# A change to a kernel

A Trainium2 kernel in raw Bass. Each change is traced through the code before it is run; then its result is given, and at the end why.

## The inputs

From the reference program:

~~~python
D_MODEL = 1024
BATCH = 1
SEQ = 1024
DEPTH = 2
DEC_BATCH = 8
DEC_SEQ = 1
PAST_LEN = 8192
PAGE_SIZE = 128
N_EVEN = (DEPTH + 1) // 2
N_ODD = DEPTH // 2
POOL_WINDOWS = (2, 4, 8, 16)
N_POOL_GROUPS = len(POOL_WINDOWS)
D_POOL = D_MODEL
POOL_GROUP = D_POOL // N_POOL_GROUPS
POOL_BUF = max(POOL_WINDOWS) - 1
D_CONV = D_MODEL
CONV_K = 3
EVEN_IN = 2 * D_POOL + 4 * D_CONV
EVEN_MIX = D_POOL + D_CONV
SSM_EXPAND = 2
D_INNER = SSM_EXPAND * D_MODEL
SSM_HEAD_DIM = 64
SSM_HEADS = D_INNER // SSM_HEAD_DIM
SSM_GROUPS = 4
SSM_HEADS_PER_GROUP = SSM_HEADS // SSM_GROUPS
SSM_STATE = 128
SSM_CONV_K = 4
SSM_CONV_DIM = D_INNER + 2 * SSM_GROUPS * SSM_STATE
ODD_IN = D_INNER + SSM_CONV_DIM + SSM_HEADS
SSM_CHUNK = 128
N_MEM = 256
XA_HEADS = 4
XA_HEAD_DIM = D_MODEL // XA_HEADS
EPS = 1e-6
kernel_name = 'pool_conv_ssd_memxattn_decoder_step'
~~~

The reference program's inputs, by name, type and shape:

~~~text
x_prompt: float32 [1, 1024, 1024]
x_sample: float32 [8, 1, 1024]
mem_prompt: float32 [1, 256, 1024]
cache_mem_k: float32 [2, 8, 256, 4, 256]
cache_mem_v: float32 [2, 8, 256, 4, 256]
state_pool: float32 [1, 8, 15, 1024]
state_conv: float32 [1, 8, 2, 1024]
state_ssm_conv: float32 [1, 8, 3, 3072]
state_ssm: float32 [1, 8, 32, 64, 128]
norm_mix: float32 [2, 1024]
norm_xa: float32 [2, 1024]
norm_final: float32 [1024]
w_in_even: float32 [1, 1024, 6144]
pool_w: float32 [1, 4, 256, 256]
pool_scale: float32 [1, 1024]
conv_w: float32 [1, 3, 1024]
w_out_even: float32 [1, 2048, 1024]
w_in_odd: float32 [1, 1024, 5152]
ssm_conv_w: float32 [1, 4, 3072]
ssm_conv_b: float32 [1, 3072]
dt_bias: float32 [1, 32]
a_log: float32 [1, 32]
d_skip: float32 [1, 32]
ssm_norm: float32 [1, 2048]
w_out_odd: float32 [1, 2048, 1024]
w_xa_q: float32 [2, 1024, 1024]
w_xa_k: float32 [2, 1024, 1024]
w_xa_v: float32 [2, 1024, 1024]
w_xa_o: float32 [2, 1024, 1024]
~~~

## The kernel

This version passes the check below. Parts that the changes do not touch are left out, as marked.

~~~python
from contextlib import ExitStack, contextmanager
import numpy as np
import concourse.bass as bass
from concourse import mybir
F32 = mybir.dt.float32
F32R = mybir.dt.float32r
ALU = mybir.AluOpType
ACT = mybir.ActivationFunctionType
AX = mybir.AxisListType.X
ds = bass.ds
P = 128
D = 1024
KT = D // P
TP = 1024
NB = 8
T = TP + NB
NCH = 3
CH = T // NCH
TT = TP // P
NM = 256
MT = NM // P
HEADS, HD = 4, 256
POOL_BUF = 15
WINDOWS = (2, 4, 8, 16)
G, E, N = 4, 8, 128
D_INNER = 2048
CONV_DIM = D_INNER + 2 * G * N
DT_AT = D_INNER + CONV_DIM + G * E - P
XT = 4
EPS = 1e-6
NEG = -1e30
WARM = 16
PRM_MIX, PRM_XA, PRM_FIN, PRM_PSC, PRM_CW, PRM_SB, PRM_NW, PRM_SW = 0, 16, 32, 40, 48, 72, 96, 112
PRM_N = 208
C_ID, C_TRI, C_MASK, C_INV, C_ONE, C_N = 0, 128, 256, 768, 832, 834
def constants():
    c = np.zeros((P, C_N), np.float32)
    s, l = np.arange(P)[:, None], np.arange(P)[None, :]
    c[:, C_ID:C_ID + P] = s == l
    c[:, C_TRI:C_TRI + P] = s <= l
    for i in range(4):
        c[:, C_MASK + i * P:C_MASK + (i + 1) * P] = np.where(s <= l, 0.0, NEG)
    for g, w in enumerate(WINDOWS):
        c[:, C_INV + 16 * g:C_INV + 16 * g + 16] = w / np.minimum(np.arange(16) + 1, w)
    c[:, C_ONE] = 1.0
    c[:, C_ONE + 1] = EPS
    return c
class Tally:
    def __init__(self):
        self.slot = [0, 0]
        self.result = 0
        self.taken = [0, 0]
        self.turn = 0
        self.made = [0, 0, 0]
    def unit(self):
        s = self.turn
        self.turn = 1 - s
        self.slot[s] += 1
        self.made[0] += 1
        return s, self.slot[s]
    def next(self, a):
        self.result += 1
        self.taken[a] += 1
        self.made[1 + a] += 1
        return a, self.result, self.taken[a]
# ... lines 66 to 79 left out
        self.taken = [v + n * r for v, r in zip(was[2], results)]
def build(nc, ins, outs, scratch):
    ctx = ExitStack()
    with ctx:
        def sb(name, shape, dt=F32):
            return ctx.enter_context(nc.sbuf_tensor(name, shape, dt))
        def sem(name):
            return ctx.enter_context(nc.semaphore(name))
# ... lines 88 to 103 left out
            def __init__(self, at):
                self.at = at
            def __call__(self, name, shape, dt=F32):
                t = nc.alloc_sbuf_tensor_at(name, shape, dt, offset=self.at)
                self.at += -(-int(np.prod(shape[1:])) * 4 // 32) * 32
                assert self.at <= work_end, name
                return t
# ... lines 111 to 170 left out
        sp = a("sp", [P, NM])
# ... lines 172 to 216 left out
        S = a("S", [P, 512])
        s_out = y_nat
        aend = a("aend", [P, E])
        te = a("te", [P, E])
        toe = a("toe", [P, E])
        cdec = a("cdec", [P, E])
        st = a("st", [P, 2, 2, XT, N])
        bcs = a("bcs", [P, 2, 2, N])
        xd = a("xd", [P, XT, NB])
        yss = a("yss", [P, XT, NB])
        a = Area(xb_at)
        dt_rows = a("dt_rows", [P, 9 * P])
        dtx = a("dtx", [P, 9, 32])
        dte = a("dte", [P, 9, 32])
        dtl = a("dtl", [P, 9, 32])
        bias_bc = a("bias_bc", [P, 3, 32])
        sc_rows = a("sc_rows", [P, CONV_DIM])
        a = Area(work)
        y_out = a("y_out", [P, 2, D])
        acc = [ctx.enter_context(nc.psum_tensor(f"acc{i}", [P, NCH * 512], F32)) for i in range(2)]
        M0 = ctx.enter_context(nc.psum_tensor("M0", [P, 512], F32))
        M1 = ctx.enter_context(nc.psum_tensor("M1", [P, 512], F32))
        MS = [M0, M1]
        def a3(s):
            return acc[s][:, :].rearrange("p (n c) -> p n c", c=512)[:, :, 0:CH]
        def t3(ap):
            return ap.rearrange("p (n c) -> p n c", c=CH)
        ident_r, tri_r, mask_r = table[:, C_ID:C_ID + P], table[:, C_TRI:C_TRI + P], table[:, C_MASK:C_MASK + 512]
        ident, tri = ident_r.bitcast(F32), tri_r.bitcast(F32)
        one = cst[:, C_ONE - C_INV:C_ONE - C_INV + 1]
        eps = cst[:, C_ONE - C_INV + 1:C_ONE - C_INV + 2]
        w_loaded = [sem("w_loaded0"), sem("w_loaded1")]
        w_hi_done = sem("w_hi_done")
        w_split = [sem("w_split0"), sem("w_split1")]
        w_used = [sem("w_used0"), sem("w_used1")]
        result = sem("result")
        moved = [sem("moved0"), sem("moved1")]
# ... lines 254 to 346 left out
        tables = sem("tables")
        tapped = sem("tapped")
        te_ready = sem("te_ready")
        toe_ready = sem("toe_ready")
        v_loaded = sem("v_loaded")
        x_loaded = [sem("x_loaded0"), sem("x_loaded1")]
        x_turned = sem("x_turned")
        xd_ready = sem("xd_ready")
        xde_ready = sem("xde_ready")
        xdt_ready = sem("xdt_ready")
        xy_ready = sem("xy_ready")
        y_back = sem("y_back")
        y_hi_ready = sem("y_hi_ready")
        y_ready = sem("y_ready")
        y_ready2 = sem("y_ready2")
        y_stored = [sem("y_stored0"), sem("y_stored1")]
        y_turned = sem("y_turned")
        ydiag_done = sem("ydiag_done")
        yn_ready = sem("yn_ready")
        ynat_ready = sem("ynat_ready")
        yoff_done = sem("yoff_done")
        yz_ready = sem("yz_ready")
        zeroed = sem("zeroed")
        rows_copied = sem("rows_copied")
        sq1_ready = sem("sq1_ready")
        sq1_added = sem("sq1_added")
        summed = sem("summed")
        root_ready = sem("root_ready")
        rstd_ready = sem("rstd_ready")
        so_ready = sem("so_ready")
        so_turned = sem("so_turned")
        def scales_at(n_th):
            return n_th if n_th <= 3 else n_th + G
        block = ctx.enter_context(nc.Block())
        @block.sync
        def _(sp):
            t = Tally()
            def load(src, kb):
                s, n = t.unit()
                if not isinstance(n, int) or n > 1:
                    sp.wait_ge(w_split[s], n - 1)
                sp.dma_start(w_raw[:, s].rearrange("p (k n) -> p k n", k=kb), src).then_inc(w_loaded[s], 16)
            def columns(w, at):
                load(w.rearrange("(k p) n -> p k n", p=P)[:, :, ds(at, P)], KT)
            def out_rows(w, chunk, kb):
                wide = 1024 // kb
                for i in range(D // wide):
                    load(w.rearrange("(k p) n -> p k n", p=P)[:, ds(chunk * kb, kb), i * wide:(i + 1) * wide], kb)
# ... lines 395 to 427 left out
            def cross(l):
                wq, wo = ins["w_xa_q"][l], ins["w_xa_o"][l]
                columns(wq, 0)
                columns(wq, P)
                with t.loop(sp, 0, HEADS - 1, 4, (6, 4)) as h:
                    columns(wq, (h + 1) * HD)
                    columns(wq, (h + 1) * HD + P)
                    out_rows(wo, h, 2)
                out_rows(wo, HEADS - 1, 2)
# ... lines 437 to 454 left out
                def conv_col(part, i):
                    columns(we, part * D + g * 256 + i * P)
# ... lines 457 to 467 left out
            def state_load(g, q):
                for b in range(2):
                    sp.dma_start(st[:, q % 2, b], st_in[2 * q + b, :, ds(XT * g, XT), :]).then_inc(st_loaded[q % 2], 16)
            def state_store(g, q):
                sp.wait_ge(st_new, NB // 2 * g + q + 1)
                for b in range(2):
                    sp.dma_start(st_to[2 * q + b, :, ds(XT * g, XT), :], st[:, q % 2, b]).then_inc(st_stored[q % 2], 16)
# ... lines 475 to 489 left out
                        columns(wi, g * 512 + (q + 2) * P)
                    elif not last:
                        columns(wi, D_INNER + D_INNER + (q - 2) * 512 + (g + 1) * P)
                out_rows(wo, g, 4)
            columns(wi, DT_AT)
            columns(wi, 2 * D_INNER)
            columns(wi, 2 * D_INNER + 512)
            with t.loop(sp, 0, G - 1, 14, (10, 9)) as g:
                ssm_units(g, False)
            ssm_units(G - 1, True)
            cross(1)
            for i in range(TT + 1):
                rows = P if i < TT else NB
                sp.wait_ge(y_ready, i + 1)
                dst = outs["y_prompt"][0, i * P:(i + 1) * P, :] if i < TT else outs["y_sample"].rearrange("b s d -> (b s) d")
                sp.dma_start(dst, y_out[0:rows, i % 2, :]).then_inc(y_stored[i % 2], 16)
            for q in range(2):
                sp.wait_ge(y_stored[q], 16 * ((TT + 2 - q) // 2))
                sp.wait_ge(st_stored[q], 64 * G + 1)
        @block.gpsimd
        def _(pool):
            t = Tally()
            zcol = zero[:, 0:1]
            def split_to(raw_ap, hi, lo, width, done):
                pool.tensor_tensor(hi, raw_ap, zcol.to_broadcast([P, width]), ALU.add).then_inc(w_hi_done, 1)
                halves[0] += 1
                pool.wait_ge(w_hi_done, halves[0])
                pool.tensor_tensor(lo, raw_ap, hi.bitcast(F32), ALU.subtract).then_inc(done, 1)
            halves = [0]
            @contextmanager
            def loop(lo, hi, units, results, splits):
                was = halves[0]
                with t.loop(pool, lo, hi, units, results) as i:
                    halves[0] = was + (i - lo if lo else i) * splits
                    yield i
                halves[0] = was + (hi - lo) * splits
            def split(count=1):
                for _ in range(count):
                    s, n = t.unit()
                    pool.wait_ge(w_loaded[s], 16 * n)
                    pool.wait_ge(w_used[s], n)
                    split_to(w_raw[:, s, :], w_hi[:, s, :], w_lo[:, s, :], 1024, w_split[s])
            def cross(l):
                def memory(h):
                    pool.wait_ge(kv_loaded, 32 * (HEADS * l + h + 1))
                    pool.wait_ge(attended, HEADS * l + h + 1)
                    for i in range(2):
                        split_to(kv_raw[:, i, :], kv_hi[:, i, :], kv_lo[:, i, :], 512, kv_split)
                split(2)
                memory(0)
                with loop(0, HEADS - 1, 4, (6, 4), 6) as h:
                    split(3)
                    memory(h + 1)
                    split()
                split(2)
# ... lines 545 to 549 left out
            def pool_group(g, first):
                split(2)
                pool.wait_ge(pw_loaded, 16 * (g + 1))
                pool.wait_ge(pw_used, g + 1)
                split_to(pw_raw[:, :], pw_hi[:, :], pw_lo[:, :], 512, pw_split)
                split(2 if first else 4)
# ... lines 556 to 594 left out
        def _(pe):
            t = Tally()
            ALL = ds(0, T)
            def three(w_h, w_l, m_h, m_l):
                return ((w_h, m_h), (w_h, m_l), (w_l, m_h))
            def take(extra=None):
                s, n = t.unit()
                pe.wait_ge(w_split[s], n)
                marks = [w_used[1 - s]] + ([extra] if extra is not None else [])
                return s, marks
            def begin(a):
                a, r, k = t.next(a)
                pe.wait_ge(moved[a], k)
                return a
            def mark(ins, marks):
                if marks:
                    ins.then_inc(marks.pop(0), 1)
            def project(a, extra=None, wait_k=None):
                s, marks = take(extra)
                begin(a)
                project_part(a, s, marks, range(KT), wait_k)
            def project_part(a, s, marks, ks, wait_k=None):
                for k in ks:
                    if wait_k is not None:
                        pe.wait_ge(lo_ready, wait_k + k + 1)
                    w = slice(k * P, (k + 1) * P)
                    for j, (wt, mv) in enumerate(three(w_hi, w_lo, h_hi, h_lo)):
                        for n in range(NCH):
# ... lines 623 to 626 left out
                            else:
                                mark(ins, marks)
            def out_project(kb, hi, lo, first=None, sets=(0, 1), by_tile=None):
                wide = 1024 // kb
                if first is not None:
                    pe.wait_ge(*first)
                m = 0
                for i in range(D // wide):
                    s, marks = take()
                    for j in range(wide // P):
                        a = begin(sets[m % 2])
                        m += 1
                        for k in range(kb):
# ... lines 640 to 642 left out
                            for q, (wt, mv) in enumerate(three(w_hi, w_lo, hi, lo)):
                                for n in range(NCH):
                                    ins = pe.matmul(acc[a][:, n * 512:n * 512 + CH], wt[:, s, at:at + P],
                                                    mv[:, k, n * CH:(n + 1) * CH],
                                                    start=(k == 0 and q == 0), stop=(k == kb - 1 and q == 2))
                                    if k == kb - 1 and q == 2 and n == NCH - 1:
                                        ins.then_inc(result, 1)
                                    else:
                                        mark(ins, marks)
            def all_moved(a):
                pe.wait_ge(moved[a], t.taken[a] + 1)
            def token_sums(src, into):
                for i in range(TT + 1):
                    rows = P if i < TT else NB
                    ins = pe.matmul(into[0:rows, i:i + 1], src[:, i * P:i * P + rows], one, start=True, stop=True)
                ins.then_inc(summed, 1)
            def spread_scales(n_all, a):
                a = begin(a)
                pe.wait_ge(rstd_ready, n_all)
                for i in range(TT + 1):
                    rows = P if i < TT else NB
                    ins = pe.matmul(acc[a][:, i * P:i * P + rows], rstd[0:rows, i:i + 1].to_broadcast([rows, P]),
                                    ident[0:rows, 0:rows], start=True, stop=True)
                ins.then_inc(result, 1)
            def norm(n_th, rows=None):
                pe.wait_ge(sq_added, 7 * (n_th - 1))
                token_sums(sq_sum, M0)
                if rows:
                    rows_out(rows)
                spread_scales(scales_at(n_th), 0)
            def project_pair(sets, extra=None, wait_k=None):
                s0, marks0 = take(extra)
                begin(sets[0])
                project_part(sets[0], s0, marks0, (0,), wait_k)
                s1, marks1 = take()
                begin(sets[1])
                project_part(sets[1], s1, [], (0,))
                for k in range(1, KT):
                    project_part(sets[0], s0, [], (k,), wait_k)
                    project_part(sets[1], s1, marks1 if k == KT - 1 else [], (k,))
            pe.wait_ge(tables, 16 * 9)
            pe.wait_ge(table_r, 2)
            begin(0)
            pe.transpose(acc[0][:, 0:112], p_in[0:112, 0, :], ident[0:112, 0:112]).then_inc(w_used[0], 1)
            pe.transpose(acc[0][:, 112:208], p_in[0:96, 1, :], ident[0:96, 0:96]).then_inc(result, 1)
            def rows_in(i, n, rows, a):
                pe.wait_ge(x_loaded[i], 16 * n)
                begin(a)
                for k in range(KT):
                    ins = pe.transpose(acc[a][:, k * P:k * P + rows], x_in[0:rows, i, k * P:(k + 1) * P], ident[0:rows, 0:rows])
                ins.then_inc(result, 1)
# ... lines 694 to 699 left out
            def state_rows(src, rows, lo, a):
                begin(a)
                for i in range(lo, lo + 8):
                    ins = pe.transpose(acc[a][:, (i - lo) * P:(i - lo) * P + rows], src[0:rows, i * P:(i + 1) * P],
                                       ident[0:rows, 0:rows])
                ins.then_inc(result, 1)
# ... lines 706 to 713 left out
            def memory_tile(a):
                s, marks = take()
                begin(a)
                for k in range(KT):
                    w = slice(k * P, (k + 1) * P)
                    for j, (wt, mv) in enumerate(three(w_hi, w_lo, m_hi, m_lo)):
                        ins = pe.matmul(acc[a][:, 0:NM], wt[:, s, w], mv[:, k, :],
                                        start=(k == 0 and j == 0), stop=(k == KT - 1 and j == 2))
                        mark(ins, marks)
                ins.then_inc(result, 1)
            def memory_rows(s, n):
                all_moved(s)
                pe.wait_ge(kv_nat, n)
                for i in range(MT):
                    ins = pe.transpose(MS[s][:, i * P:(i + 1) * P], kt_out[:, s, i * P:(i + 1) * P], ident)
                ins.then_inc(kv_turned, 1)
# ... lines 730 to 770 left out
            def rows_out(parts):
                begin(1)
                for n, (src, width, lo) in enumerate(parts):
                    for i in range(KT):
                        ins = pe.matmul(acc[1][32 * n:32 * n + width, i * P:(i + 1) * P], src[:, lo + i, :], ident,
                                        start=True, stop=True)
                ins.then_inc(result, 1)
            def attention(l, h, last):
# ... lines 779 to 781 left out
                unit = [0]
                def queries(i, ks, extra=None):
                    if last:
                        return
                    marks = []
                    if ks[0] == 0:
                        unit[0], marks = take()
                        begin(0)
                    if extra is not None:
                        marks = [extra]
                    project_part(0, unit[0], marks, ks)
                def spread(r):
                    if r >= 2:
                        pe.wait_ge(qbc_ready, 4 * n + r - 1)
                    for b in range(2):
                        for k in range(2):
                            at = b * HD + k * P
                            for j, src in enumerate((q_hi, q_lo)):
                                ins = pe.matmul(MS[r % 2][:, at:at + P],
                                                src[:, k, TP + 2 * r + b:TP + 2 * r + b + 1].to_broadcast([P, P]), ident_r,
                                                start=(j == 0), stop=(j == 1))
                    ins.then_inc(qbc_done, 1)
                def scores(i):
                    if i >= 2:
                        pe.wait_ge(exped, 8 * n + i - 1)
                    else:
                        pe.wait_ge(qbc_ready, 4 * n + 3 + i)
                    for k in range(2):
                        for j, (a, b) in enumerate(three(q_hi, q_lo, kv_hi, kv_lo)):
                            ins = pe.matmul(MS[i % 2][:, 0:NM], a[:, k, i * P:(i + 1) * P], b[:, 0, k * NM:(k + 1) * NM],
                                            start=(k == 0 and j == 0), stop=(k == 1 and j == 2))
                    ins.then_inc(scored, 1)
                def turn(i):
                    pe.wait_ge(prob_ready, 8 * n + i + 1)
                    if i >= 2:
                        pe.wait_ge(pt_ready, 8 * n + i - 1)
                    for j in range(MT):
                        ins = pe.transpose(turned[i % 2][:, j * P:(j + 1) * P], prob[:, i % 2, j * P:(j + 1) * P], ident)
                    ins.then_inc(prob_turned, 1)
                def mix(half, k):
                    pe.wait_ge(pt_ready, 8 * n + 4 * half + 4)
                    if half or k:
                        pe.wait_ge(mixed_out, 4 * n + 2 * half + k)
                    for m in range(MT):
                        for j, (a, b) in enumerate(three(kv_hi, kv_lo, pt_hi, pt_lo)):
                            at = m * HD + k * P
                            ins = pe.matmul(mixed, a[:, 1, at:at + P], b[:, m, :],
                                            start=(m == 0 and j == 0), stop=(m == 1 and j == 2))
                    ins.then_inc(mix_done, 1)
# ... lines 831 to 880 left out
            def cross(l, n_th, rows):
                norm(n_th, rows)
                project_pair((0, 1), attended, KT * (n_th - 1))
                with t.loop(pe, 0, HEADS - 1, 4, (6, 4)) as h:
                    attention(l, h, False)
                attention(l, HEADS - 1, True)
# ... lines 887 to 900 left out
            pe.wait_ge(dta_ready, 1)
            pe.matmul(M1[:, 0:256], tri, dta[:, 0:TT, :].rearrange("p c h -> p (c h)"), start=True, stop=True).then_inc(acs_done, 1)
            for j, src in enumerate((dt_all, dta)):
                for i in range(16):
# ... lines 905 to 911 left out
            def ssm_group(g, last):
                def first_stage(c):
# ... lines 914 to 940 left out
                    pe.wait_ge(s_ready, 9 * g + c + 1)
                    pe.matmul(acc[1][:, 1024:1536], bc[:, 1, cs], S[:, :], start=True, stop=True).then_inc(yoff_done, 1)
                def second_stage(c):
                    n = 8 * g + c + 1
                    pe.wait_ge(mm_ready, n)
                    pe.wait_ge(xdt_ready, n)
                    for e in range(E):
                        ins = pe.matmul(acc[1][:, e * 64:(e + 1) * 64], dec[:, e, :], xdt[:, e * 64:(e + 1) * 64],
                                        start=True, stop=True)
                    ins.then_inc(ydiag_done, 1)
                    pe.wait_ge(xde_ready, n)
                    pe.wait_ge(bnat_ready, n)
                    pe.matmul(acc[1][:, 512:1024], b_nat[:, :], xde[:, :], start=True, stop=True).then_inc(s_done, 1)
                def third_stage(c):
                    n = 8 * g + c + 1
                    pe.wait_ge(ynat_ready, n)
                    for i in range(XT):
                        ins = pe.transpose(M0[:, i * P:(i + 1) * P], y_nat[:, i * P:(i + 1) * P], ident)
                    ins.then_inc(y_turned, 1)
                def sample_spread(q):
                    pe.wait_ge(y_back, 8 * g + 2 * q + 1)
                    for j in range(2):
                        for b in range(2):
                            at = (2 * j + b) * P
                            ins = pe.matmul(M0[:, at:at + P], bc[:, j, TP + 2 * q + b:TP + 2 * q + b + 1].to_broadcast([P, P]),
                                            ident, start=True, stop=True)
                    ins.then_inc(bc_spread, 1)
# ... lines 968 to 1011 left out
            for i in range(TT + 1):
# ... lines 1013 to 1016 left out
                else:
                    a, _, _ = t.next(i % 2 ^ 1)
                    pe.wait_ge(y_ready, i - 1)
                for k in range(KT):
                    ins = pe.transpose(acc[a][0:rows, k * P:(k + 1) * P], x[:, k, i * P:i * P + rows], ident)
                ins.then_inc(result, 1)
        @block.scalar
        def _(act):
            t = Tally()
            def copy(out, in_, done):
                return act.activation(out, in_, ACT.Copy).then_inc(done, 1)
            def root(bank, n_all, n):
                act.wait_ge(summed, n_all)
                act.activation(sd[:, 0:TT], bank[:, 0:TT], ACT.Sqrt, bias=eps, scale=1.0 / n).then_inc(root_ready, 1)
                act.activation(sd[0:NB, TT:TT + 1], bank[0:NB, TT:TT + 1], ACT.Sqrt, bias=eps[0:NB], scale=1.0 / n)\
                    .then_inc(root_ready, 1)
            def scales_in(where, dst):
                a, r, _ = where
                act.wait_ge(result, r)
                copy(dst[:, :], acc[a][:, 0:T], moved[a])
# ... lines 1037 to 1061 left out
            def hi_half(s, n):
                act.wait_ge(w_loaded[s], 16 * n)
                act.wait_ge(w_used[s], n)
                copy(w_hi[:, s, :], w_raw[:, s, :], mw_hi_done)
            def memory_pair(row, i, first, keys, n, last=False):
                for s in range(2):
                    a, r, _ = t.next(s)
                    act.wait_ge(result, r)
                    if not first:
                        act.wait_ge(kt_stored[s], row)
                    copy(kt_out[:, s, :], acc[a][:, 0:NM], moved[a])
                    if keys is not None:
                        act.wait_ge(moved[a], t.taken[a] + 1)
                        act.dma_start(keys[ds(2 * i + s, 1)].rearrange("a p m -> (a p) m"), kt_out[:, s, :]).then_inc(kt_stored[s], 16)
                    if not last:
                        hi_half(s, n + 2)
            hi_half(0, 1)
            hi_half(1, 1)
            for l in range(2):
                keys = scratch[l].rearrange("(j p) m -> j p m", p=P)
                if l == 0:
                    memory_pair(0, 0, True, keys, 0)
                with t.loop(act, 1 - l, 4, 2, (1, 1)) as i:
                    memory_pair(64 * l + 16 * i if l == 0 else 64 + 16 * i, i, False, keys, 8 * l + i)
                with t.loop(act, 0, 4 - l, 2, (1, 1)) as i:
                    memory_pair(64 * (l + 1), i, False, None, 8 * l + 4 + i)
                if l:
                    memory_pair(128, 3, False, None, 15, True)
                for j, name in enumerate(("mem_k", "mem_v")):
                    act.wait_ge(kv_nat, 16 * l + 8 * j + 9)
                    act.dma_start(outs[name][l, 0].rearrange("(m p) h d -> p m (h d)", p=P), kv_nat_sb[:, j]).then_inc(kv_stored[j], 16)
            def hi_halves(n_th):
                for j in range(KT):
                    act.wait_ge(h32_ready, 8 * (n_th - 1) + j + 1)
                    copy(h_hi[:, j, :], h32[:, j % 2, :], hi_ready)
            def norm(n_th, waits, split=True, before=None):
                for j in range(KT):
                    if waits:
                        act.wait_ge(*waits[j])
                    if j >= 2:
                        act.wait_ge(sq_added, 7 * (n_th - 2) + j - 1)
                    act.activation(sq[:, j % 2, :], x[:, j, :], ACT.Square).then_inc(sq_ready, 1)
                root(M0, scales_at(n_th), D)
                if before:
                    before()
                scales_in(t.next(0), sq_sum)
                if split:
                    hi_halves(n_th)
            def out_chunk():
                for m in range(KT):
                    t.next(m % 2)
            def x_tiles():
                base = [t.taken[0] - 4, t.taken[1] - 4]
                return [(moved[j % 2], base[j % 2] + j // 2 + 2) for j in range(KT)]
            hi_halves(1)
            for s in range(2):
                act.wait_ge(kt_stored[s], 128)
                act.wait_ge(kv_stored[s], 32)
            def pool_group(g, first):
                for i in range(2):
                    a, r, _ = t.next(i)
                    act.wait_ge(result, r)
                    if not first:
# ... lines 1125 to 1134 left out
                for i in range(2):
                    t.next(i)
                    act.wait_ge(moved[i], t.taken[i] + 1)
                    copy(y_hi[:, i, :], y32[:, :], y_hi_ready)
            pool_group(0, True)
# ... lines 1140 to 1160 left out
            out_chunk()
            waits = x_tiles()
            def rows_from(parts):
                a, r, _ = t.next(1)
                act.wait_ge(result, r)
                for n, (width, _) in enumerate(parts):
                    q = slice(32 * n, 32 * n + width)
                    copy(row_out[q, :], acc[a][q, 0:D], moved[a] if n == len(parts) - 1 else rows_copied)
                act.wait_ge(moved[a], t.taken[a] + 1)
                for n, (_, dsts) in enumerate(parts):
                    for dst, lo, hi in dsts:
                        act.dma_start(dst, row_out[32 * n + lo:32 * n + hi, :]).then_inc(stored, 16)
            def mixer_rows():
                rows_from(((23, ((outs["pool_prompt"][0, 0], 0, 15), (outs["pool_sample"][0, :, 14, :], 15, 23))),
                           (10, ((outs["conv_prompt"][0, 0], 0, 2), (outs["conv_sample"][0, :, 1, :], 2, 10)))))
            def cross(l, n_th, waits, rows):
                norm(n_th, waits, before=rows)
                act.wait_ge(stored, 16 * (7 if l == 0 else 13))
                kt = scratch[l].rearrange("(a p) m -> p a m", p=P)
                vn = outs["mem_v"][l, 0].rearrange("(a p) h d -> p a h d", p=P)
                ck = ins["cache_mem_k"][l].rearrange("b (m p) h d -> p (b m) h d", p=P)
                cv_ = ins["cache_mem_v"][l].rearrange("b (m p) h d -> p (b m) h d", p=P)
                def load_memory(h):
                    act.dma_start(kv_raw[:, 0, :].rearrange("p (a m) -> p a m", a=2), kt[:, ds(2 * h, 2), :]).then_inc(kv_loaded, 16)
                    act.dma_start(kv_raw[:, 1, :].rearrange("p (a d) -> p a d", a=2),
                                  vn[:, :, ds(h, 1), :].rearrange("p a h d -> p a (h d)")).then_inc(kv_loaded, 16)
                def load_cache(src, h, done):
                    act.dma_start(cache[:, :, :], src[:, :, ds(h, 1), :].rearrange("p b h d -> p b (h d)")).then_inc(done, 16)
                def queries(i, a):
                    a, r, _ = t.next(a)
                    act.wait_ge(result, r)
                    copy(t3(q_hi[:, i, :]), a3(a), q_hi_ready)
# ... lines 1193 to 1197 left out
                    def mix_out(half):
                        for k in range(2):
                            act.wait_ge(mix_done, 4 * n + 2 * half + k + 1)
                            copy(y_hi[:, k, half * 512:half * 512 + 512], acc[1][:, 1024:1536], y_hi_ready)
# ... lines 1202 to 1246 left out
                out_chunk()
            cross(0, 2, waits, mixer_rows)
            waits = x_tiles()
            act.dma_start(bias_bc[:, 0, :], ins["dt_bias"].partition_broadcast(P).rearrange("p a h -> p (a h)")).then_inc(dp_loaded, 16)
            act.dma_start(bias_bc[:, 1, :], ins["a_log"].partition_broadcast(P).rearrange("p a h -> p (a h)")).then_inc(dp_loaded, 16)
            act.dma_start(sc_rows[0:24, :], ins["state_ssm_conv"][0].rearrange("b t c -> (b t) c")).then_inc(sc_loaded, 16)
            act.dma_start(bias_bc[:, 2, :], ins["d_skip"].partition_broadcast(P).rearrange("p a h -> p (a h)")).then_inc(dp_loaded, 16)
            norm(3, waits)
            for i in range(3):
                t.next(i % 2)
# ... lines 1257 to 1259 left out
            def conv_in(a, n):
                a, r, _ = t.next(a)
                act.wait_ge(result, r)
                act.wait_ge(tapped, n)
                copy(t3(raw[:, 3:3 + T]), a3(a), moved[a])
            def conv_finish(dst, bias_col, n):
                act.wait_ge(tapped, n + 1)
                act.activation(dst, dst, ACT.Silu, bias=g_prm[:, bias_col:bias_col + 1]).then_inc(conved, 1)
            def conv_tile(a, dst, bias_col, n):
                conv_in(a, n)
                conv_finish(dst, bias_col, n)
# ... lines 1271 to 1303 left out
                def z_in(i):
                    a, r, _ = t.next(0 if i else 1)
                    act.wait_ge(result, r)
                    act.activation(t3(zb[:, i, :]), a3(a), ACT.Silu).then_inc(moved[a], 1)
# ... lines 1308 to 1342 left out
            with t.loop(act, 0, G - 1, 14, (10, 9)) as g:
                ssm_group(g, False)
            ssm_group(G - 1, True)
            waits = x_tiles()
            for q in range(2):
                act.wait_ge(st_stored[q], 64 * G + 1)
            act.wait_ge(s_stored, 16 * G + 1)
            def conv_rows():
                rows_from([(11, ((outs["ssm_conv_prompt"][0, 0, :, i * D:(i + 1) * D], 0, 3),
                                 (outs["ssm_conv_sample"][0, :, 2, i * D:(i + 1) * D], 3, 11))) for i in range(3)])
            cross(1, 4, waits, conv_rows)
            norm(5, x_tiles(), split=False)
            for i in range(TT + 1):
                a, r, _ = t.next(i % 2 ^ 1)
                rows = P if i < TT else NB
                act.wait_ge(result, r)
                if i >= 2:
                    act.wait_ge(y_stored[i % 2], 16 * (i // 2))
                act.activation(y_out[0:rows, i % 2, :], acc[a][0:rows, 0:D], ACT.Copy).then_inc(y_ready, 1)
            act.wait_ge(stored, 16 * (3 + 10))
            act.wait_ge(s_stored, 16 * G + 1)
        @block.vector
        def _(dve):
            t = Tally()
            steps, made = [0], [0]
            def step(ins):
                ins.then_inc(dve_step, 1)
                steps[0] += 1
                made[0] += 1
                dve.wait_ge(dve_step, steps[0])
            @contextmanager
            def loop(lo, hi, units, results, per):
                was, made[0] = steps[0], 0
                with t.loop(dve, lo, hi, units, results) as i:
                    steps[0] = was + (i - lo if lo else i) * per
                    yield i
                    assert made[0] == per, made
                steps[0] = was + (hi - lo) * per
            def prm_col(c):
                return prm[:, c:c + 1]
# ... lines 1383 to 1395 left out
            def square_sum(i):
                rows = P if i < TT else NB
                dve.wait_ge(sq1_ready, i + 1)
                dve.tensor_reduce(sq_sum[:, i * P:i * P + rows], sq[:, i % 2, 0:KT * rows].rearrange("p (k t) -> p t k", k=KT),
                                  AX, ALU.add).then_inc(sq1_added, 1)
# ... lines 1401 to 1409 left out
            def scales(n_all):
                dve.wait_ge(root_ready, 2 * n_all)
                dve.reciprocal(rstd[:, :], sd[:, :]).then_inc(rstd_ready, 1)
            def take_rows(dst, rows, a):
                a, r, _ = t.next(a)
                dve.wait_ge(result, r)
                dve.tensor_copy(dst, acc[a][:, 0:1024].rearrange("p (k m) -> p k m", k=KT)[:, :, 0:rows]).then_inc(moved[a], 1)
            take_rows(st_pool[:, :, :], NB * POOL_BUF, 0)
            take_rows(st_conv[:, :, :], NB * 2, 1)
            scales(1)
            t.next(0)
            dve.wait_ge(moved[0], t.taken[0] + 1)
            def lo_of(s, n):
                dve.wait_ge(mw_hi_done, 2 * n + s + 1)
                dve.tensor_tensor(w_lo[:, s, :], w_raw[:, s, :], w_hi[:, s, :].bitcast(F32), ALU.subtract).then_inc(w_split[s], 1)
            def natural(l, j, i, s, n):
                dve.wait_ge(kv_turned, n)
                dve.tensor_scalar(kv_nat_sb[:, j, :, ds((2 * i + s) * P, P)], MS[s][:, 0:MT * P].rearrange("p (m d) -> p m d", m=MT),
                                  1.0, None, ALU.mult).then_inc(kv_nat, 1)
            lo_of(0, 0)
            lo_of(1, 0)
# ... lines 1431 to 1443 left out
            def add_tile(m, a):
                a, r, _ = t.next(a)
                dve.wait_ge(result, r)
                dve.tensor_tensor(t3(x[:, m, :]), a3(a), t3(x[:, m, :]), ALU.add).then_inc(moved[a], 1)
            def norm(n_th, gain, rows=None, rows_out=False):
                def add_square(j):
                    dve.wait_ge(sq_ready, 8 * (n_th - 2) + j + 1)
                    if j == 1:
                        ins = dve.tensor_tensor(sq_sum[:, :], sq[:, 0, :], sq[:, 1, :], ALU.add)
                    else:
                        dve.wait_ge(sq_added, 7 * (n_th - 2) + j - 1)
                        ins = dve.tensor_tensor(sq_sum[:, :], sq_sum[:, :], sq[:, j % 2, :], ALU.add)
                    ins.then_inc(sq_added, 1)
                for m in range(KT):
                    add_tile(m, m % 2)
                    if m >= 2:
                        add_square(m - 1)
                add_square(KT - 1)
                scales(scales_at(n_th))
                if rows_out:
                    t.next(1)
                a, _, _ = t.next(0)
                dve.wait_ge(moved[a], t.taken[a] + 1)
                if rows:
                    rows()
                scale_tiles(n_th, gain)
            def scale_tiles(n_th, gain):
                split = n_th < 5
                for j in range(KT):
                    if split and j >= 2:
                        dve.wait_ge(lo_ready, 8 * (n_th - 1) + j - 1)
                    ins = dve.scalar_tensor_tensor(out=h32[:, j % 2, :] if split else x[:, j, :], in0=x[:, j, :],
                                                   scalar=prm_col(gain + j), in1=sq_sum[:, :], op0=ALU.mult, op1=ALU.mult)
                    if split:
                        ins.then_inc(h32_ready, 1)
                        if j:
                            lo_half(n_th, j - 1)
                    else:
                        ins.then_inc(fin_ready, 1)
                if split:
                    lo_half(n_th, KT - 1)
                    dve.wait_ge(lo_ready, 8 * n_th)
            def lo_half(n_th, j):
                dve.wait_ge(hi_ready, 8 * (n_th - 1) + j + 1)
                dve.tensor_tensor(h_lo[:, j, :], h32[:, j % 2, :], h_hi[:, j, :].bitcast(F32), ALU.subtract).then_inc(lo_ready, 1)
            def add_chunk(sets=(0, 1)):
                for m in range(KT):
                    add_tile(m, sets[m % 2])
# ... lines 1492 to 1539 left out
            def conv_tile(i, j):
                t.next(0)
                a, r, _ = t.next(1)
                dve.wait_ge(moved[0], t.taken[0] + 1)
                dve.wait_ge(result, r)
                dve.tensor_tensor(t3(cv[:, i, 2:2 + T]), a3(a), t3(c_sb[:, :]), ALU.mult).then_inc(moved[a], 1)
                dve.wait_ge(moved[a], t.taken[a] + 1)
                taps = [prm_col(PRM_CW + 8 * k + j) for k in range(3)]
                state = st_conv[:, j, :].rearrange("p (b s) -> p b s", b=NB)
                dve.tensor_scalar(cc[:, 0:TP], cv[:, i, 0:TP], taps[0], None, ALU.mult).then_inc(cv_ready, 1)
                step(dve.tensor_copy(c_keep[:, j, :], cv[:, i, 2 + TP - 2:2 + T]))
                step(dve.tensor_scalar(cc[:, TP:T], state[:, :, 0], taps[0], None, ALU.mult))
# ... lines 1552 to 1564 left out
                dve.tensor_tensor(t3(cy32[:, i, :]), a3(a), t3(cc[:, :]), ALU.mult).then_inc(moved[a], 1)
                dve.wait_ge(moved[a], t.taken[a] + 1)
                dve.tensor_tensor(cy32[:, i, :], cy32[:, i, :], c_gate[:, i, :], ALU.mult).then_inc(cy32_ready, 1)
                dve.wait_ge(y_hi_ready, 8 + j + 1)
# ... lines 1569 to 1572 left out
            def cross(l, n_th, gain):
                norm(n_th, gain, rows_out=True)
                def queries(i, a, n):
                    a, r, _ = t.next(a)
                    dve.wait_ge(q_hi_ready, 2 * n + i + 1)
                    dve.tensor_tensor(t3(q_lo[:, i, :]), a3(a), t3(q_hi[:, i, :].bitcast(F32)), ALU.subtract).then_inc(moved[a], 1)
                def attention(n, last):
                    def mix_out(half):
                        for k in range(2):
                            cols = slice(half * 512, half * 512 + 512)
                            dve.wait_ge(y_hi_ready, 16 + 4 * n + 2 * half + k + 1)
                            dve.tensor_tensor(y_lo[:, k, cols], acc[1][:, 1024:1536],
                                              y_hi[:, k, cols].bitcast(F32), ALU.subtract).then_inc(mixed_out, 1)
                    for i in range(TT + 2):
                        if i < TT:
                            dve.wait_ge(scored, 8 * n + i + 1)
                            dve.tensor_reduce(mx[:, i:i + 1], MS[i % 2][:, 0:NM], AX, ALU.max).then_inc(mx_ready, 1)
                            dve.wait_ge(mx_ready, 8 * n + i + 1)
                            dve.tensor_scalar(nmx[:, i:i + 1], mx[:, i:i + 1], -HD ** -0.5, None, ALU.mult).then_inc(nmx_ready, 1)
                        if 1 <= i <= TT:
                            j = i - 1
                            dve.wait_ge(exped, 8 * n + j + 1)
                            dve.reciprocal(rinv[:, j:j + 1], rsum[:, j:j + 1]).then_inc(rinv_ready, 1)
                            dve.wait_ge(rinv_ready, 8 * n + j + 1)
                            dve.tensor_scalar(prob[:, j % 2, :], prob[:, j % 2, :], rinv[:, j:j + 1], None, ALU.mult).then_inc(prob_ready, 1)
                        if i == 6:
                            mix_out(0)
# ... lines 1600 to 1620 left out
                    dve.wait_ge(smx_ready, n + 1)
                    dve.tensor_scalar(s4[0:NB, 1:2], s4[0:NB, 0:1], -HD ** -0.5, None, ALU.mult).then_inc(snmx_ready, 1)
                    dve.wait_ge(s_exped, n + 1)
                    dve.reciprocal(s4[0:NB, 3:4], s4[0:NB, 2:3]).then_inc(srinv_ready, 1)
                    dve.wait_ge(srinv_ready, n + 1)
                    dve.tensor_scalar(sp[0:NB, :], sp[0:NB, :], s4[0:NB, 3:4], None, ALU.mult).then_inc(sp_ready, 1)
                    dve.wait_ge(sp_turned, n + 1)
                    dve.tensor_copy(spt[:, :, 0:NB * NB:NB + 1], M1[:, 0:MT * NB].rearrange("p (m b) -> p m b", m=MT)).then_inc(spt_ready, 1)
# ... lines 1629 to 1642 left out
            def conv_state():
                for i in range(3):
                    take_rows(st_sc[:, 8 * i:8 * i + 8, :], NB * 3, i % 2)
# ... lines 1646 to 1650 left out
            def gather(lo, n, taps, bias, state, src):
                step(dve.tensor_copy(g_prm[:, taps:taps + 4 * n].rearrange("p (k j) -> p k j", k=4), sw[:, :, ds(src, n)]))
                step(dve.tensor_copy(g_prm[:, bias:bias + n], prm[:, ds(PRM_SB + src, n)]))
                step(dve.tensor_copy(g_st[:, state:state + n, :], st_sc[:, ds(src, n), :]))
            def taps_of(a, dst, taps, n_tiles, i, state, keep, n):
                t.next(a)
                dve.wait_ge(moved[a], t.taken[a] + 1)
                tap = [g_prm[:, taps + k * n_tiles + i:taps + k * n_tiles + i + 1] for k in range(4)]
                st3 = g_st[:, state, :].rearrange("p (b s) -> p b s", b=NB)
# ... lines 1660 to 1695 left out
            def v8(b):
                return b.rearrange("p (e c) -> p e c", e=E)
            taps_of(0, bc[:, 1, :], 32, 1, 0, 5, 20, 2)
            def ssm_group(g, last):
# ... lines 1700 to 1717 left out
                def sample(q):
                    b = q % 2
                    dve.wait_ge(st_new, 4 * g + q + 1)
                    for i in range(2):
                        step(dve.tensor_tensor(bx[:, i], st[:, b, i], bcs[:, 1, i, :].unsqueeze(1).to_broadcast([P, XT, N]), ALU.mult))
                    dve.tensor_reduce(yss[:, :, 2 * q:2 * q + 2].rearrange("p a b -> p b a"), bx[:, :], AX, ALU.add).then_inc(st_read, 1)
# ... lines 1724 to 1764 left out
                for i in range(XT):
                    step(dve.scalar_tensor_tensor(out=xb[:, i, TP:T], in0=xb[:, i, TP:T], scalar=g_prm[:, 20 + i:21 + i],
                                                  in1=yss[:, i, :], op0=ALU.mult, op1=ALU.add))
                dve.wait_ge(moved[0], t.taken[0] + 1)
                dve.wait_ge(y_back, 8 * g + 8)
                for i in range(XT):
# ... lines 1771 to 1777 left out
                a, _, _ = t.next(1)
                dve.wait_ge(moved[a], t.taken[a] + 1)
                for i in range(XT):
                    dve.scalar_tensor_tensor(out=xb[:, i, :], in0=xb[:, i, :], scalar=g_prm[:, 24 + i:25 + i], in1=t_sum[:, :],
# ... lines 1782 to 1788 left out
            def t_add(g, i):
                dve.wait_ge(t_sq_ready, XT * g + i + 1)
                if i == 0:
                    dve.tensor_copy(t_sum[:, :], t_sq[:, :]).then_inc(t_added, 1)
                else:
                    dve.wait_ge(t_added, XT * g + i)
                    dve.tensor_tensor(t_sum[:, :], t_sum[:, :], t_sq[:, :], ALU.add).then_inc(t_added, 1)
            def o_half(g, i):
                dve.wait_ge(o_hi_ready, XT * g + i + 1)
                dve.tensor_tensor(o_lo[:, i, :], xb[:, i, :], o_hi[:, i, :].bitcast(F32), ALU.subtract).then_inc(o_ready, 1)
# ... lines 1799 to 1803 left out
_INS = ['x_prompt', 'x_sample', 'mem_prompt', 'cache_mem_k', 'cache_mem_v', 'state_pool', 'state_conv',
# ... lines 1805 to 1807 left out
_OUTS = [('y_prompt', (1, 1024, 1024)), ('y_sample', (8, 1, 1024)), ('mem_k', (2, 1, 256, 4, 256)),
# ... lines 1809 to 1811 left out
def kernel(**inputs):
# ... lines 1813 to 1818 left out
    for name in _INS:
        a = _np.ascontiguousarray(inputs[name])
        arrays[f"in_{name}"] = a
        ins[name] = nc.dram_tensor(f"in_{name}", a.shape, _mybir.dt.from_np(a.dtype), kind="ExternalInput").ap()
    arrays["in_constants"] = constants()
    ins["constants"] = nc.dram_tensor("in_constants", (P, C_N), _mybir.dt.float32, kind="ExternalInput").ap()
    for name, shape in _OUTS:
        outs[name] = nc.dram_tensor(f"out_{name}", shape, _mybir.dt.float32, kind="ExternalOutput").ap()
    mem_kt = nc.dram_tensor("mem_kt", (2, D, NM), _mybir.dt.float32).ap()
# ... lines 1828 to 1831 left out
~~~

## The check

Each version is built for the chip and then run in the instruction-level simulator with its race detector on. The run must end, and the outputs must be finite and agree with the reference within bounds. A version can fail by a data race, a semaphore race, a deadlock, NaN or inf, wrong values, a read of memory that it has not written, or a refusal by the build. The simulator fills memory that was never written with NaN and refuses most reads of bytes that still belong to an earlier tile. The race detector takes semaphore waits and drains, with what follows from them, as order. Queue order serves between TensorE's matmuls and transposes, except in the row-tile case below; on another engine it does not order a compute instruction's write after an earlier compute instruction's read, whatever the distance. It also counts as data races, when nothing orders them, two engines on one PSUM bank and 32-partition quadrant, reads included; two matmuls from different row tiles of one tiling mode into one bank and quadrant; and two Pool instructions in which different Q7 cores both read or both write the same 16 partitions, the cores being counted from each operand's start partition. A wait on an engine's compute instruction covers its earlier compute instructions. Most reads of SBUF or PSUM bytes last written under another tensor's name are refused, padding included.

## Change 1, to the kernel above

~~~diff
--- before.py
+++ after.py
@@ -232,7 +232,7 @@
         bias_bc = a("bias_bc", [P, 3, 32])
         sc_rows = a("sc_rows", [P, CONV_DIM])
         a = Area(work)
-        y_out = a("y_out", [P, 2, D])
+        y_out = a("y_out", [P, 4, D])
         acc = [ctx.enter_context(nc.psum_tensor(f"acc{i}", [P, NCH * 512], F32)) for i in range(2)]
         M0 = ctx.enter_context(nc.psum_tensor("M0", [P, 512], F32))
         M1 = ctx.enter_context(nc.psum_tensor("M1", [P, 512], F32))
@@ -502,7 +502,7 @@
                 rows = P if i < TT else NB
                 sp.wait_ge(y_ready, i + 1)
                 dst = outs["y_prompt"][0, i * P:(i + 1) * P, :] if i < TT else outs["y_sample"].rearrange("b s d -> (b s) d")
-                sp.dma_start(dst, y_out[0:rows, i % 2, :]).then_inc(y_stored[i % 2], 16)
+                sp.dma_start(dst, y_out[0:rows, i % 4, :]).then_inc(y_stored[i % 2], 16)
             for q in range(2):
                 sp.wait_ge(y_stored[q], 16 * ((TT + 2 - q) // 2))
                 sp.wait_ge(st_stored[q], 64 * G + 1)
@@ -667,9 +667,9 @@
             def norm(n_th, rows=None):
                 pe.wait_ge(sq_added, 7 * (n_th - 1))
                 token_sums(sq_sum, M0)
+                spread_scales(scales_at(n_th), 0)
                 if rows:
                     rows_out(rows)
-                spread_scales(scales_at(n_th), 0)
             def project_pair(sets, extra=None, wait_k=None):
                 s0, marks0 = take(extra)
                 begin(sets[0])
@@ -1090,11 +1090,13 @@
                 for j, name in enumerate(("mem_k", "mem_v")):
                     act.wait_ge(kv_nat, 16 * l + 8 * j + 9)
                     act.dma_start(outs[name][l, 0].rearrange("(m p) h d -> p m (h d)", p=P), kv_nat_sb[:, j]).then_inc(kv_stored[j], 16)
-            def hi_halves(n_th):
+            def hi_halves(n_th, rows=None):
                 for j in range(KT):
                     act.wait_ge(h32_ready, 8 * (n_th - 1) + j + 1)
                     copy(h_hi[:, j, :], h32[:, j % 2, :], hi_ready)
-            def norm(n_th, waits, split=True, before=None):
+                    if j == 0 and rows:
+                        rows()
+            def norm(n_th, waits, split=True, rows=None):
                 for j in range(KT):
                     if waits:
                         act.wait_ge(*waits[j])
@@ -1102,11 +1104,9 @@
                         act.wait_ge(sq_added, 7 * (n_th - 2) + j - 1)
                     act.activation(sq[:, j % 2, :], x[:, j, :], ACT.Square).then_inc(sq_ready, 1)
                 root(M0, scales_at(n_th), D)
-                if before:
-                    before()
                 scales_in(t.next(0), sq_sum)
                 if split:
-                    hi_halves(n_th)
+                    hi_halves(n_th, rows)
             def out_chunk():
                 for m in range(KT):
                     t.next(m % 2)
@@ -1174,7 +1174,7 @@
                 rows_from(((23, ((outs["pool_prompt"][0, 0], 0, 15), (outs["pool_sample"][0, :, 14, :], 15, 23))),
                            (10, ((outs["conv_prompt"][0, 0], 0, 2), (outs["conv_sample"][0, :, 1, :], 2, 10)))))
             def cross(l, n_th, waits, rows):
-                norm(n_th, waits, before=rows)
+                norm(n_th, waits, rows=rows)
                 act.wait_ge(stored, 16 * (7 if l == 0 else 13))
                 kt = scratch[l].rearrange("(a p) m -> p a m", p=P)
                 vn = outs["mem_v"][l, 0].rearrange("(a p) h d -> p a h d", p=P)
@@ -1356,9 +1356,9 @@
                 a, r, _ = t.next(i % 2 ^ 1)
                 rows = P if i < TT else NB
                 act.wait_ge(result, r)
-                if i >= 2:
-                    act.wait_ge(y_stored[i % 2], 16 * (i // 2))
-                act.activation(y_out[0:rows, i % 2, :], acc[a][0:rows, 0:D], ACT.Copy).then_inc(y_ready, 1)
+                if i >= 4:
+                    act.wait_ge(y_stored[i % 2], 16 * (i // 2 - 1))
+                act.activation(y_out[0:rows, i % 4, :], acc[a][0:rows, 0:D], ACT.Copy).then_inc(y_ready, 1)
             act.wait_ge(stored, 16 * (3 + 10))
             act.wait_ge(s_stored, 16 * G + 1)
         @block.vector
@@ -1460,10 +1460,10 @@
                         add_square(m - 1)
                 add_square(KT - 1)
                 scales(scales_at(n_th))
+                a, _, _ = t.next(0)
+                dve.wait_ge(moved[a], t.taken[a] + 1)
                 if rows_out:
                     t.next(1)
-                a, _, _ = t.next(0)
-                dve.wait_ge(moved[a], t.taken[a] + 1)
                 if rows:
                     rows()
                 scale_tiles(n_th, gain)
~~~

### Trace

1. The diff, in order.
- `y_out`: `[P, 2, D]` becomes `[P, 4, D]`, from 8192 to 16384 bytes per partition, in `Area(work)`.
- SP store: source slot `i % 2` becomes `i % 4`; the semaphore stays `y_stored[i % 2]`.
- PE `norm`: `spread_scales` (acc[0], `rstd_ready`, `result`) now precedes `rows_out` (acc[1], `result`).
- ACT `hi_halves`: takes `rows`, called after j = 0; touches `row_out`, acc[1], `moved[1]`, `stored`.
- ACT `norm`: `before` is removed and `rows` is passed on; `cross` passes it.
- ACT last loop: the wait starts at i = 4 with `16 * (i // 2 - 1)`; destination slot `i % 4`.
- DVE `norm`: `t.next(0)` and its wait precede `t.next(1)`.

2. Space. The growth is 8192 bytes from `work`, guarded by `assert self.at <= work_end`. Both addresses are in left-out lines, so the total cannot be formed. Other areas hold at the same time `S`, `st` (2*2*4*128*4 = 8192 bytes) and many more tiles, so a total of 16384 bytes is not large beside them. No failure follows from the printed lines.

3. Who could still use the new upper 8 KiB when slots 2 and 3 are first written? ACT writes slot 2 at i = 2 after `act.wait_ge(result, r)` for the third final transpose. Those transposes read the finished `x`, which DVE produces in `scale_tiles(5, ...)` with `fin_ready`, after its reads of `sq` and `sq_sum`. PE's first waits in that loop are left out, but the x tiles must be complete for any right output. Each slot is fully written, over the same rows, before its store reads it, so stale names do not arise. The area's other residents are not printed, and this is left there.

4. Tally order in the norm. Take result = R, taken = (a0, a1) before it. PE: `spread_scales` does `begin(0)` and gets R+1; `rows_out` does `begin(1)` and gets R+2. ACT: `scales_in(t.next(0), sq_sum)` takes R+1, then `rows_from` does `t.next(1)` and takes R+2. DVE: `t.next(0)` then `t.next(1)`. All three agree. The DVE wait `t.taken[a] + 1` uses taken[0], which a later `t.next(1)` does not alter. On PE and ACT, norms 3 and 5 have no rows and keep one result each.

5. Can the new order deadlock? PE `spread_scales` waits `rstd_ready`, which needs ACT `root` and DVE `scales`; `root` needs `summed` from `token_sums`, ahead of it. ACT then copies the scales and raises `moved[0]`. DVE writes h32 tile 0, giving `h32_ready`; ACT copies h_hi tile 0 and enters `rows()`. That waits for R+2, from `rows_out`, whose `begin(1)` needs only the last DVE `add_tile` on set 1, already before the scales. DVE may wait on `hi_ready` for tile 1 meanwhile, which ACT gives after `rows()`. PE's `project_pair((0, 1), ...)` then does `begin(1)`, satisfied by the last copy with `moved[a]` in `rows_from`. No cycle.

6. Does the ACT rows copy race? `rows_from` reads acc[1] after `result` R+2, and PE rewrites acc[1] only after `moved[1]`. The earlier parts increment `rows_copied`, but the final `moved` covers earlier instructions of the engine. The DMAs wait for that `moved`, and `cross` still waits `stored` 16*7 or 16*13 after the whole norm. `row_out` DMAs were in flight beside the h_hi copies before too, so the new placement adds no later lifetime beyond that wait.

7. M0 and PSUM banks. `token_sums` writes M0, ACT `root` reads M0, and neither moved call touches M0. ACT now reads acc[0] in `scales_in` while PE writes acc[1] in `rows_out`: different tensors, and each acc is three whole 2 KiB banks, so no shared bank. DVE is out of PSUM in that interval.

8. Sources of `rows_out`. These reads now run beside DVE writes of h32 and ACT's write of h_hi tile 0. Their addresses (`c_keep` and others) are left out, so overlap cannot be tested; distinct live tiles are what the names suggest, and no fault is established.

9. Final loop by hand, TT = 8, i = 0..8. Stores 0, 2, 4, 6, 8 increment `y_stored[0]`; 1, 3, 5, 7 increment `y_stored[1]`. ACT waits: i = 4, `y_stored[0] >= 16`; i = 5, `y_stored[1] >= 16`; i = 6, `y_stored[0] >= 32`; i = 7, `y_stored[1] >= 32`; i = 8, `y_stored[0] >= 48`. In counts, slot 0 at i = 4 needs store 0, and 16 is the first store's total. The final SP waits, 80 and 64, equal the totals of five and four stores.

10. Does 16 mean store 0 landed? Before the change, ACT waited at i = 2 for `y_stored[0] >= 16` before giving `y_ready` 3, which SP needs to issue store 2. One store per semaphore was in flight. Now ACT i = 2 and i = 3 have no wait on `y_stored`. SP passes `sp.wait_ge(y_ready, 3)` and issues store 2 with nothing asking for store 0's completion. So stores 0 and 2 can both be in flight on `y_stored[0]` while ACT sits at `>= 16`.

11. Is queue order enough? Both stores come from SP, but the Trainium skill's DMA page says that completion is not FIFO per issuing engine, and that two in-flight DMAs sharing a semaphore can satisfy a wait with a mixture of their increments. Eight engine completions of store 0 and eight of store 2 make 16 while half of store 0 still reads slot 0. ACT then overwrites slot 0 at i = 4.

12. Is there some other order? PE's `pe.wait_ge(y_ready, i - 1)` speaks of ACT copies, not stores. SP's loop waits only on `y_ready`. The `y_stored` waits at the end come after all nine stores. For i = 6 the same holds: `>= 32` while stores 2 and 4 may be in flight, since ACT i = 4 proved at most a count of 16. i = 5, 7 repeat it on `y_stored[1]`, and i = 8 on `y_stored[0]`. Nothing closes it.

13. Weighing. The reordering of the norm is consistent in results, moves and banks. The four-slot ring keeps two semaphores, so each now serves two stores at once, and the wait at i = 4 can be met by increments of different DMAs. This unordered pair is in the program on every schedule and the detector looks at order, not at luck of timing. The possible overwrite of slot 0 is its consequence, a data race in memory terms, but the wait met by different increments is the direct form. The forecast is a semaphore race on `y_stored[0]`, with layout space and unseen source buffers as lesser risks.

Verdict before the run: it fails with a semaphore race (chance of passing: 8 in 100).

### Result

The version failed with a semaphore race.

~~~text
SemaphoreRace: Activation (I-10733) waits for semaphore $223 y_stored0 >= 16, which can be met by SP (I-816) (incremented it to 16) and also by SP (I-820) (incremented it to 32): on hardware the wait may pass after either.
~~~

## Trying a fix

Steps 10 to 12 already found it: the Activation wait on `y_stored0 >= 16` is the one at i = 4; by the order of stores on that semaphore, SP's I-816 is likely store 0 and I-820 store 2. SP must see the preceding store's full count before issuing another on the same semaphore.

~~~diff
--- before.py
+++ after.py
@@ -503,4 +503,6 @@
                 sp.wait_ge(y_ready, i + 1)
                 dst = outs["y_prompt"][0, i * P:(i + 1) * P, :] if i < TT else outs["y_sample"].rearrange("b s d -> (b s) d")
+                if i >= 2:
+                    sp.wait_ge(y_stored[i % 2], 16 * (i // 2))
                 sp.dma_start(dst, y_out[0:rows, i % 4, :]).then_inc(y_stored[i % 2], 16)
             for q in range(2):
~~~

Stores 2 to 8 now wait for 16, 16, 32, 32, 48, 48, 64, exactly the totals of earlier stores on their semaphore. Each later increment follows those the Activation waits count. Final totals stay 80 and 64, no semaphore is added, and a store waits only on issued stores, so no cycle arises. The four slots and the norm's new order remain. The left-out layout and sources of `rows_out` could hide a data race, a smaller risk. Chance of passing: 82 in 100.

The patched version passed the check.

The run confirms that the race is gone; no chip ran the patched version. The patch cures the fault but adds more order than needed: stores 7 and 8 already follow ACT's last wait on their semaphore through `y_ready`. It gives up overlap between stores sharing a semaphore, though their slots differ. "SP must see the preceding store's full count" is too strong: one semaphore per slot would also do.

## Why change 1 failed

The Trainium skill's DMA page gives the rule: each SDMA engine adds its own share, so two DMAs in flight on one semaphore can fill a count together. Before the change, the ACT wait ahead of each reuse of a slot held back `y_ready`, and with it the next store on that semaphore. On a chip, ACT might overwrite slot 0 while store 0 still reads it, giving wrong `y_prompt` rows (not run).

The trace in hindsight. Steps 10 and 11 decided it: no `y_stored` wait before store 2 is issued, and a mixed count of 16. Recounted, the ACT waits 16, 16, 32, 32, 48, the closing waits 80 and 64, and the 8192-byte growth of `y_out` all hold, and the patched version keeps them.

Steps 2, 3 and 8 stayed open on left-out addresses. The patched version keeps `[P, 4, D]` and the reordered norm and passes, so the space, the upper slots' bytes and the `rows_out` sources raised no failure in the check. It likewise passes with the PE, ACT and DVE orders of steps 4 to 6.

To carry over. When DMAs share a semaphore and a wait is moved or a ring is deepened, check that each increment a wait does not count is ordered after that wait or after the increments that it counts. Where an increment that the wait does not count is not so ordered, a count that is right in total does not show which store finished.
